# A change to a kernel

A Trainium2 kernel in raw Bass. Each change is traced through the code before it is run; then its result is given, and at the end why.

## The inputs

From the reference program:

~~~python
D_MODEL = 1024
BATCH = 1
SEQ = 512
DEPTH = 2
DEC_BATCH = 8
DEC_SEQ = 4
PAST_LEN = 512
PAGE_SIZE = 128
NSA_HEADS = 16
NSA_KV_HEADS = 4
NSA_GROUP = NSA_HEADS // NSA_KV_HEADS
HEAD_DIM = D_MODEL // NSA_HEADS
NSA_KV_WIDTH = NSA_KV_HEADS * HEAD_DIM
CMP_STRIDE = 16
CMP_BLOCK = 2 * CMP_STRIDE
SEL_BLOCK = 64
TOP_N = 16
WINDOW = 512
Q_BLOCK = 128
ROPE_THETA = 10000.0
NSA_PROJ = NSA_HEADS * HEAD_DIM + 6 * NSA_KV_WIDTH + 3 * NSA_HEADS
GLA_HEADS = 4
GLA_DK = D_MODEL // 2 // GLA_HEADS
GLA_DV = D_MODEL // GLA_HEADS
GLA_GATE_RANK = 16
GLA_GATE_TEMP = 16.0
GLA_CHUNK = 64
GLA_PROJ = 2 * GLA_HEADS * GLA_DK + 2 * GLA_HEADS * GLA_DV + GLA_GATE_RANK
FFN_DIM = 2816
CONV_WIDTH = 3
N_NSA_LAYERS = (DEPTH + 1) // 2
N_GLA_LAYERS = DEPTH // 2
NORM_EPS = 1e-6
NEG_BIG = -1e30
FORCE = 1e6
kernel_name = "nsa_gla_convffn_hybrid_step"
~~~

The reference program's inputs, by name, type and shape:

~~~text
x_prompt: float32 [1, 512, 1024]
x_sample: float32 [8, 4, 1024]
cache_nsa_kv: float32 [1, 40, 128, 4, 4, 64]
state_win_kv: float32 [1, 8, 512, 2, 4, 64]
state_gla: float32 [1, 8, 4, 128, 256]
state_ffn_conv: float32 [2, 8, 2, 2816]
page_table: int32 [8, 4]
norm_gain: float32 [2, 4, 1024]
nsa_w_in: float32 [1, 1024, 2608]
nsa_cmp_pe: float32 [1, 2, 32, 64]
nsa_cmp_w: float32 [1, 2, 32, 64, 64]
nsa_w_o: float32 [1, 1024, 1024]
gla_w_in: float32 [1, 1024, 3088]
gla_w_gate_up: float32 [1, 16, 512]
gla_b_gate: float32 [1, 512]
gla_norm_gain: float32 [1, 256]
gla_w_o: float32 [1, 1024, 1024]
ffn_w_up: float32 [2, 1024, 5632]
ffn_conv_w: float32 [2, 3, 2816]
ffn_conv_b: float32 [2, 2816]
ffn_w_down: float32 [2, 2816, 1024]
~~~

## The kernel

This version passes the check below. Parts that the changes do not touch are left out, as marked.

~~~python
from contextlib import ExitStack, contextmanager
import numpy as np
import concourse.bass as bass
from concourse import mybir
F32 = mybir.dt.float32
F16 = mybir.dt.float16
BF16 = mybir.dt.bfloat16
I32 = mybir.dt.int32
ALU = mybir.AluOpType
ACT = mybir.ActivationFunctionType
AX = mybir.AxisListType
P = 128
D = 1024
KD = D // P
SEQ = 512
DB, DS = 8, 4
SAMP = DB * DS
T = SEQ + SAMP
HALF = T // 2
NT = 5
PAST = 512
PAGE = 128
NPAGE = PAST // PAGE
HEADS, KVH, GRP, DH = 16, 4, 4, 64
# ... lines 25 to 28 left out
GH, DK, DV = 4, 128, 256
GPROJ = 2 * GH * DK + 2 * GH * DV + 16
F = 2816
KF = F // P
SCALE = DH ** -0.5
NEG = -1e30
# ... lines 35 to 41 left out
C_CMPP = C_TRI1 + P
C_NEW = C_CMPP + 4 * 32
C_WIN = C_NEW + DB * 32
C_CMPS = C_WIN + 4
# ... lines 46 to 89 left out
def since(count):
    return max(count, 0) if type(count) is int else count
# ... lines 92 to 101 left out
class Core:
# ... lines 103 to 108 left out
        self.identb = sb("identb", [P, P], BF16)
        self.maskb = sb("maskb", [P, C_COS - C_TRIN], BF16)
# ... lines 111 to 119 left out
        self.ps = ctx.enter_context(nc.psum_tensor("ps", [P, 8, 512], F32))
# ... lines 121 to 137 left out
    def sig(self, name):
        if name not in self.signals:
            self.signals[name] = self.stage_ctx.enter_context(
                self.nc.semaphore(name, num=STAGE_SEMS + len(self.signals)))
        return self.signals[name]
    @contextmanager
    def stage(self):
        with self.nc.Block() as block:
            yield block
        self.nc.all_engine_barrier(sems_to_clear=range(STAGE_SEMS, STAGE_SEMS + len(self.signals)))
        self.stage_ctx.close()
        self.signals.clear()
def load_block(core, sp, seg, i, k, first):
# ... lines 151 to 155 left out
    dst = core.wst[:, k, 0:width].rearrange("p (a c) -> p a c", a=src.shape[1])
# ... lines 157 to 225 left out
    core.stream = [
        (QKV // P, 8 * P, tokens_major(io["nsa_w_in"][0], 0)),
        (KD, 8 * P, features(io["nsa_w_o"][0])), *ffn[0],
        (2 * GH * DK // P, 8 * P, features(io["gla_w_in"][0])),
        (2 * GH * DV // P, 8 * P, tokens_major(io["gla_w_in"][0], 2 * GH * DK)),
        (KD, 8 * P, features(io["gla_w_o"][0])), *ffn[1]]
    core.starts = [sum(s[0] for s in core.stream[:n]) for n in range(len(core.stream))]
def setup(core):
    nc, io = core.nc, core.io
    ps = core.ps
    with ExitStack() as own:
        xtok = core.sb("xtok", [P, NT, D], F32, own)
        rows = core.sb("rows", [20, 2, F], F32, own)
# ... lines 239 to 309 left out
    nc, ps = core.nc, core.ps
# ... lines 311 to 313 left out
        core.sig(n) for n in ("y_scaled", "x_ready", "square_ready", "square_used", "h_ready", "h_hi", "h_lo"))
# ... lines 315 to 390 left out
def token_major(core, seg, dest, roped=None):
    nc, ps = core.nc, core.ps
# ... lines 393 to 397 left out
    with ExitStack() as own:
        swap = core.sb("swap", [P, NT, 256], F32, own) if roped else None
        with core.stage() as block:
# ... lines 401 to 404 left out
            def _(pe):
                def body(i):
                    for g in range(2):
# ... lines 408 to 410 left out
                        for t in range(NT):
                            rows = P if t < 4 else SAMP
# ... lines 413 to 423 left out
            def _(act):
                def body(i):
                    for g in range(2):
                        n = 2 * i + g
                        col = n * 256
                        for t in range(3):
                            tiles = 2 if t < 2 else 1
                            rows = P if t < 2 else SAMP
# ... lines 432 to 479 left out
        self.kcT = core.sb("kcT", [DH, DB + 1, P], F32, ctx)
        self.vcT = core.sb("vcT", [DH, DB + 1, P], F32, ctx)
def compress(core, cmp, units, loads):
    nc, ps = core.nc, core.ps
    turned, moved, summed, shifted, combined, biased = (core.sig(n) for n in (
        "taps_turned", "taps_moved", "chunks_summed", "second_shifted", "blocks_combined", "pe_projected"))
    moved_act = core.sig("taps_moved_act")
    w_in, cleared = core.sig("cmp_w_in"), core.sig("cmp_cleared")
    n_q = len(units) * 16
    with ExitStack() as own:
# ... lines 490 to 494 left out
        bias = core.sb("cmp_bias", [DH, 2], F32, own)
        def move(eng, copy, q, j, signal):
# ... lines 497 to 499 left out
            for par in range(2):
                dst = pairs[j * DH:(j + 1) * DH, q % 2, 0:4 * n].rearrange("p (u a n) -> p u a n", u=2, a=2)[:, :, par]
# ... lines 502 to 590 left out
        self.qs = core.sb("q_sample", [DH, DB, 64], F32, ctx)
        self.qblk = core.sb("q_blocks", [P, DB, 2, 64], F32, ctx)
# ... lines 593 to 595 left out
def attention_inputs(core, at, kk):
    nc, ps, io = core.nc, core.ps, core.io
# ... lines 598 to 600 left out
        core.sig(n) for n in ("qs_turned", "qs_moved", "qblk_zeroed", "gates_turned", "gates_moved"))
    with ExitStack() as own:
# ... lines 603 to 606 left out
        with core.stage() as block:
# ... lines 608 to 612 left out
            def _(pe):
# ... lines 614 to 621 left out
                for t in range(NT):
                    rows = P if t < 4 else SAMP
# ... lines 624 to 643 left out
                for c in range(3):
                    for t in range(DS):
                        rows = slice(64, P) if c == 2 else slice(0, 64)
# ... lines 647 to 653 left out
            def _(act):
                act.wait_ge(core.sig("gate_w_in"), 16)
                act.wait_ge(zeroed, 1)
                act.copy(gwhi[:, :, :], gw[:, :, :]).then_inc(gw_cast, 1)
                for n in range(8):
                    act.wait_ge(keys_turned, n + 1)
                    act.copy(kk[0:DH, n // 4, n % 4, :], ps[0:DH, n % 4, :]).then_inc(keys_hi, 1)
                act.wait_ge(gates_summed, 1)
                act.activation(at.gates[:, 0:4, :], ps[:, 4, 0:192].rearrange("p (t c) -> p t c", c=48),
                               ACT.Exp, scale=-1.0).then_inc(gates_done, 1)
                act.activation(at.gates[0:SAMP, 4, :], ps[0:SAMP, 4, 192:240], ACT.Exp, scale=-1.0).then_inc(gates_done, 1)
            @block.vector
            def _(dve):
                dve.memset(at.gates[:, 4, :], 0.0).then_inc(zeroed, 1)
                dve.memset(at.gate_rows[:, :, :], 0.0).then_inc(zeroed, 1)
                dve.memset(at.qblk[:, :, :, :], 0.0).then_inc(zeroed, 1)
# ... lines 670 to 683 left out
                for g in range(KVH):
                    p0 = (g % 2) * DH
                    dve.tensor_copy(at.qblk[p0:p0 + DH, :, g // 2, g * 16:g * 16 + 16],
                                    at.qs[:, :, g * 16:g * 16 + 16]).then_inc(q_moved, 1)
# ... lines 688 to 698 left out
def prompt_attention(core, at, cmp, kk):
    nc, ps = core.nc, core.ps
# ... lines 701 to 706 left out
     attended, coef_step, parts_taken, parts_added, out_turned, out_hi, out_lo, tables_set) = (
        core.sig(n) for n in names)
# ... lines 709 to 715 left out
    with ExitStack() as own:
# ... lines 717 to 723 left out
        mx, shift = sb("row_max", [P, 2, 2, 4]), sb("shifts", [P, 2, 2, SEQ], BF16)
        pT = sb("prob_T", [P, 2, 4, SEQ])
# ... lines 726 to 731 left out
        with core.stage() as block:
            @block.tensor
            def _(pe):
# ... lines 735 to 741 left out
                def row_scores(g, hh, i):
                    n = 4 * g + hh
                    w = (i + 1) * P
                    for y in range(2):
                        pe.wait_ge(maxed, since(8 * n + 2 * i + y - 1))
# ... lines 747 to 753 left out
                        last.then_inc(scored, 1)
# ... lines 755 to 768 left out
                def body(g):
# ... lines 770 to 787 left out
                    for u in range(U):
                        for q in (qh, ql):
                            last = pe.matmul(ps[:, OUTB, u * 32:u * 32 + 32], q[:, u // 4, (u % 4) * P:(u % 4 + 1) * P],
                                             kcc[:, :], start=False, stop=(u == U - 1 and q is ql))
# ... lines 792 to 807 left out
                    pe.wait_ge(v_staged, 2 * g + 2)
                    for hh in range(4):
# ... lines 810 to 819 left out
                        for i in range(4):
                            pe.wait_ge(exp_done, 4 * n + i + 1)
                            for y in range(2):
                                for j in range(i + 1):
                                    last = pe.matmul(ps[:, OUTB + y, i * VD:(i + 1) * VD],
                                                     pT[:, y, j, i * P:(i + 1) * P], vg[:, j, y, :],
                                                     start=(j == 0), stop=(j == i))
                        last.then_inc(attended, 1)
# ... lines 828 to 831 left out
            def _(act):
                def heads_of_out(g):
                    for a in range(2):
                        act.wait_ge(out_turned, 2 * g + a - 1)
                        act.copy(core.hhi[:, 2 * g + a - 2, 0:SEQ], ps[:, MAXB[a], :]).then_inc(out_hi, 1)
                def body(g):
                    act.wait_ge(cmp_scored, since(g))
                    act.copy(kcc[0:DH, :], cmp.kcT[:, DB, bass.ds(g * 32, 32)]).then_inc(kc_hi, 1)
                    for hh in range(4):
                        act.wait_ge(qT_turned, 4 * g + hh + 1)
                        act.copy(qh[:, hh, :], ps[:, hh, :]).then_inc(q_hi, 1)
# ... lines 843 to 845 left out
                    act.activation(pc[:, :, :], pc[:, :, :], ACT.Exp, scale=SCALE).then_inc(exp_cmp, 1)
                    def expo(hh, j):
                        n = 4 * g + hh
                        act.wait_ge(keys_scored, 4 * n + j + 1)
                        act.wait_ge(attended, since(n))
                        b = (j % 2) * 2
                        act.activation(pT[:, :, j, j * P:SEQ], ps[:, b:b + 2, j * P:SEQ], ACT.Exp, scale=SCALE
# ... lines 853 to 856 left out
                    for a in range(2):
                        act.copy(og[:, :, a * P:(a + 1) * P].rearrange("p i (h d) -> p h i d", d=DH),
# ... lines 859 to 867 left out
            def _(dve):
                dve.memset(onesb[:, :], 1.0).then_inc(tables_set, 1)
                dve.tensor_scalar(nident[:, :], core.identb[:, :], -1.0, None, ALU.mult).then_inc(tables_set, 1)
# ... lines 871 to 877 left out
                def body(g):
                    dve.wait_ge(vc_turned, since(g))
                    dve.tensor_copy(vcx[:, :, :], cmp.vcT[:, DB, bass.ds(g * 32, 32)].unsqueeze(1)
                                    .broadcast_to([DH, 4, 32])).then_inc(vc_staged, 1)
                    dve.wait_ge(kc_hi, g + 1)
                    dve.tensor_tensor(kcc[DH:P, :], cmp.kcT[:, DB, bass.ds(g * 32, 32)], kcc[0:DH, :],
# ... lines 884 to 888 left out
                    for i in range(4):
                        rows = slice(i * 32, i * 32 + 32)
                        dve.tensor_copy(vcz[rows, i, :], ps[rows, OUTB + 1, 0:DH]).then_inc(vc_by_tile, 1)
                    dve.wait_ge(cmp_scored, g + 1)
                    s3 = ps[:, OUTB, :].rearrange("p (u n) -> p u n", n=32)
                    dve.tensor_reduce(mc[:, :], s3, AX.X, ALU.max).then_inc(cmp_step, 1)
                    dve.wait_ge(cmp_step, 5 * g + 1)
                    dve.tensor_scalar(mc[:, :], mc[:, :], NEG / 10, None, ALU.max).then_inc(cmp_step, 1)
                    dve.wait_ge(cmp_step, 5 * g + 2)
                    dve.tensor_tensor(pc[:, :, :], s3, mc[:, :].unsqueeze(2).broadcast_to([P, U, 32]),
# ... lines 899 to 901 left out
                    def shifts(hh, i):
                        n, w = 4 * g + hh, (i + 1) * P
                        dve.wait_ge(attended, since(n - 1))
                        for y in range(2):
                            dve.wait_ge(scored, 8 * n + 2 * i + y + 1)
                            dve.tensor_reduce(mx[:, hh % 2, y, i:i + 1], ps[:, MAXB[y], 0:w], AX.X, ALU.max
                                              ).then_inc(maxed, 1)
                        for y in range(2):
                            dve.wait_ge(maxed, 8 * n + 2 * i + y + 1)
                            dve.tensor_scalar(shift[:, hh % 2, y, i * P:w], nident[:, :], mx[:, hh % 2, y, i:i + 1],
                                              None, ALU.mult).then_inc(shifts_ready, 1)
                    def combine(hh):
                        n = 4 * g + hh
                        dve.wait_ge(attended, n + 1)
# ... lines 916 to 922 left out
                        dve.tensor_tensor(coef[:, :, :], coef[:, :, :],
                                          at.gates[:, 0:4, bass.ds(g * 12 + hh * 3 + 1, 2)].rearrange("p i y -> p y i"),
                                          ALU.mult).then_inc(coef_step, 1)
                        dve.wait_ge(coef_step, 3 * n + 3)
                        dve.tensor_tensor(part[:, hh % 2, :, :, :], both[:, :, :, 0:DH],
                                          coef[:, :, :].unsqueeze(3).broadcast_to([P, 2, 4, DH]), ALU.mult
# ... lines 929 to 932 left out
                    dve.tensor_reduce(sc[:, :], pc[:, :, :], AX.X, ALU.add).then_inc(cmp_step, 1)
# ... lines 934 to 938 left out
                    dve.tensor_tensor(
                        sc[:, :].rearrange("p (h i) -> p h i", i=4), sc[:, :].rearrange("p (h i) -> p h i", i=4),
                        at.gates[:, 0:4, bass.ds(g * 12, 12)].rearrange("p i (h c) -> p h i c", c=3)[:, :, :, 0],
                        ALU.mult).then_inc(cmp_recip, 1)
                    dve.wait_ge(cmp_recip, 3 * g + 3)
                    dve.tensor_tensor(pc[:, :, :], pc[:, :, :], sc[:, :].unsqueeze(2).broadcast_to([P, U, 32]),
                                      ALU.mult).then_inc(cmp_step, 1)
# ... lines 946 to 956 left out
            def _(pool):
                q4 = lambda g: at.qkv[:, 0:4, bass.ds(g * 256, 256)].rearrange("p i (h d) -> p i h d", d=DH)
# ... lines 959 to 964 left out
                pool.memset(vg[:, :, :, DH:VD], 1.0).then_inc(core.sig("ones_set"), 1)
                stage_q(0)
                def body(g):
                    pool.wait_ge(attended, since(4 * g))
                    for y in range(2):
                        v = at.qkv[:, 0:4, bass.ds(g * DH + (VS, VW)[y], DH)]
                        pool.tensor_copy(vg[:, :, y, 0:DH], v).then_inc(v_staged, 1)
                    for hh in range(4):
                        n = 4 * g + hh
                        pool.wait_ge(out_set, 2 * g + 2)
                        pool.wait_ge(parts_taken, n + 1)
                        for y in range(2):
                            o = og[:, :, hh * DH:(hh + 1) * DH]
                            pool.wait_ge(parts_added, since(2 * n + y))
                            pool.tensor_tensor(o, o, part[:, hh % 2, y, :, :], ALU.add).then_inc(parts_added, 1)
                        if hh == 0 and not (type(g) is int and g == KVH - 1):
                            stage_q(g + 1)
                run(pool, KVH, body)
def sample_attention(core, at, cmp):
    nc, ps, io = core.nc, core.ps, core.io
    names = ("page_in", "vc_turned", "vc_moved", "keys_filled", "k_landed", "v_landed0", "v_landed1", "k_turned",
             "kT_moved_dve", "kT_moved_act", "rows_staged", "v_staged", "s_scored", "s_max", "s_exp", "s_sum",
             "s_scaled", "s_turned", "s_moved", "s_attended", "s_out", "s_spread", "s_hi", "s_lo")
    (page_in, vc_turned, vc_moved, keys_filled, k_landed, v_landed0, v_landed1, k_turned, kT_dve, kT_act, staged,
# ... lines 989 to 995 stand in the diff
        kn, vn = sb("k_rows", [P, 2, NPAGE, 256]), sb("v_rows", [P, 2, 2, NPAGE, 256])
        kTb = sb("kT_batch", [P, 2, 2, T])
        qst, qcs, vcs = sb("q_stage", [P, 2, 64]), sb("qc_stage", [DH, P]), sb("vc_stage", [P, 2, DH])
        prob, pcs = sb("s_prob", [P, T]), sb("s_pcmp", [64, P])
        pT, pcT = sb("s_probT", [P, 5, P]), sb("s_pcmpT", [P, 64])
        mx2, mx = sb("s_max2", [P, 2]), sb("s_mx", [P, 2])
        sums, coef = sb("s_sums", [P, 2]), sb("s_coef", [P, 2])
        vc = sb("vc", [P, DB, DH])
        outs, oT = sb("s_outs", [P, DB, 64]), sb("s_oT", [P, KD, SAMP])
        with core.stage() as block:
            @block.sync
            def _(sp):
                sp.dma_start(pages[:, :], io["page_table"].rearrange("(o b) n -> o (b n)", o=1)).then_inc(
                    page_in, 16)
                sp.wait_ge(page_in, 16)
                def body(i):
                    for par in range(2):
                        b = 2 * i + par
                        ids = [sp.value_load(pages[0:1, bass.ds(b * NPAGE + n, 1)], min_val=0,
                                             max_val=io["cache_nsa_kv"].shape[1] - 1) for n in range(NPAGE)]
                        sp.wait_ge(k_turned, since(4 * b))
# ... lines 1017 to 1030 stand in the diff
                for b in range(DB):
                    last = pe.transpose(ps[:, 7, b * DH:(b + 1) * DH], cmp.vcT[:, b, :], core.ident[0:DH, 0:DH])
                last.then_inc(vc_turned, 1)
                def turn_keys(b):
                    pe.wait_ge(k_landed, 16 * 5 * (b + 1))
                    pe.wait_ge(kT_dve, since(2 * b))
                    pe.wait_ge(kT_act, since(2 * b))
                    for y in range(2):
                        for u in range(2):
                            for n in range(NPAGE):
# ... lines 1041 to 1076 stand in the diff
                            for y in range(2):
                                c = y * 64 + u * 32
                                for n in range(4):
                                    pe.matmul(out, vn[:, par, y, n, u * P:(u + 1) * P], pT[:, n, c:c + 32],
                                              start=(y == 0 and n == 0), stop=False)
                                v = (VS, VW)[y] + u * P
                                pe.matmul(out, at.qkv[0:SAMP, 4, v:v + P], pT[0:SAMP, 4, c:c + 32],
                                          start=False, stop=False)
# ... lines 1085 to 1093 stand in the diff
                def move_keys(b):
                    for u in range(2):
                        act.wait_ge(k_turned, 4 * b + 3 + u)
                        act.wait_ge(scored, since(b))
                        act.copy(kTb[:, 1, u, 0:PAST], ps[:, 2 + u, :]).then_inc(kT_act, 1)
                def body(i):
                    for par in range(2):
                        b = 2 * i + par
                        act.wait_ge(maxed, 5 * b + 5)
# ... lines 1103 to 1115 stand in the diff
                act.copy(core.hhi[:, :, SEQ:T], oT[:, :, :]).then_inc(s_hi, 1)
            @block.vector
            def _(dve):
                dve.memset(sums[:, :], 1.0).then_inc(keys_filled, 1)
                dve.memset(mx[:, :], 0.0).then_inc(keys_filled, 1)
                dve.memset(qcs[:, :], 0.0).then_inc(keys_filled, 1)
                dve.tensor_copy(kTb[:, :, :, PAST:T], at.kTn[:, :, :, :]).then_inc(keys_filled, 1)
                dve.wait_ge(vc_turned, 1)
# ... lines 1124 to 1129 stand in the diff
                        dve.wait_ge(scored, since(b))
                        dve.tensor_copy(kTb[:, 0, u, 0:PAST], ps[:, u, :]).then_inc(kT_dve, 1)
# ... lines 1132 to 1148 stand in the diff
                        dve.reciprocal(coef[:, :], coef[:, :]).then_inc(summed, 1)
                        dve.wait_ge(summed, 3 * b + 2)
                        dve.tensor_tensor(coef[:, :], coef[:, :], at.gate_rows[:, b, :], ALU.mult).then_inc(summed, 1)
# ... lines 1152 to 1168 stand in the diff
                        src = outs[(g % 2) * DH:(g % 2) * DH + DH, :, g * 16:g * 16 + 16].rearrange(
                            "p b (a c t) -> p c a b t", a=2, c=2)[:, c]
                        dst = oT[c * DH:c * DH + DH, 2 * g:2 * g + 2, :].rearrange("p a (b t) -> p a b t", t=DS)
                        dve.tensor_copy(dst, src).then_inc(spread, 1)
                dve.wait_ge(s_hi, 1)
                dve.tensor_tensor(core.hlo[:, :, SEQ:T], oT[:, :, :], core.hhi[:, :, SEQ:T], ALU.subtract).then_inc(s_lo, 1)
def features_to_y(core, seg, moving, parts, epilogue=None):
    nc, ps = core.nc, core.ps
    first = core.starts[seg]
    n_tiles = core.stream[seg][0] // parts
    kt = core.stream[seg][1] // P
    per = 4 // parts
    y_taken, y_sq, y_added, cleared = core.sig("y_taken"), core.sig("y_squared"), core.sig("ssq_added"), core.sig("ssq_cleared")
    hi, lo = moving
    extra = epilogue or {}
    with core.stage() as block:
        @block.sync
        def _(sp):
            load_stage(core, sp, seg, first)
            if "sync" in extra:
                extra["sync"](sp)
        @block.tensor
        def _(pe):
            if "tensor" in extra:
                extra["tensor"](pe)
            def body(i):
                for k in range(4):
# ... lines 1196 to 1201 left out
                    for h in range(2):
                        cols = slice(h * HALF, (h + 1) * HALF)
                        last = product(pe, ps[:, bank + h, 0:HALF], [(a, part * kt + a) for a in range(kt)],
# ... lines 1205 to 1222 left out
        def _(dve):
# ... lines 1224 to 1227 left out
            def body(i):
                for j in range(per):
                    m = i * per + j
                    dve.wait_ge(core.w_used, first + (m + 1) * parts)
                    dve.tensor_copy(core.yT[:, m, :].rearrange("p (h c) -> p h c", h=2),
                                    ps[:, (j % 2) * 2:(j % 2) * 2 + 2, 0:HALF]).then_inc(y_taken, 1)
# ... lines 1234 to 1243 left out
GW = 2 + SEQ + DB * (DS + 2)
def ffn_up(core, l, seg, ghi, glo, kept):
    nc, ps = core.nc, core.ps
# ... lines 1247 to 1249 left out
    with ExitStack() as own:
# ... lines 1251 to 1254 left out
        later = lambda x: x.rearrange("p (b j) -> p b j", j=DS + 2)
        with core.stage() as block:
# ... lines 1257 to 1260 left out
            def _(pe):
                def body(i):
                    for k in range(4):
# ... lines 1264 to 1270 left out
                        for h in range(2):
                            cols = slice(h * HALF, (h + 1) * HALF)
                            last = product(pe, ps[:, 4 * q + 2 * val + h, 0:HALF], [(a, a) for a in range(KD)],
# ... lines 1274 to 1278 left out
            def _(act):
                act.wait_ge(cleared, 1)
                def body(i):
                    for q in range(2):
# ... lines 1283 to 1286 left out
                        act.copy(gate[:, q, 2:2 + HALF], ps[:, 4 * q, 0:HALF]).then_inc(gate_in, 1)
                        act.copy(gate[:, q, 2 + HALF:2 + SEQ], ps[:, 4 * q + 1, 0:SEQ - HALF]).then_inc(gate_in, 1)
                        act.copy(later(gate[:, q, 2 + SEQ:GW])[:, :, 2:],
                                 ps[:, 4 * q + 1, SEQ - HALF:HALF].rearrange("p (b t) -> p b t", t=DS)).then_inc(gate_in, 1)
                        act.copy(later(gate[:, q, 2 + SEQ:GW])[:, :, 0:2],
# ... lines 1292 to 1298 left out
                        act.copy(ghi[:, m, :], gp[:, q, :]).then_inc(g_hi, 1)
                run(act, KF // 2, body)
            @block.vector
            def _(dve):
                dve.memset(gate[:, :, 0:2], 0.0).then_inc(cleared, 1)
                def body(i):
                    for q in range(2):
# ... lines 1306 to 1309 left out
                        dve.tensor_scalar(cv[:, q, :], gate[:, q, 0:GW - 2], tap(0), tap(3), ALU.mult, ALU.add).then_inc(conv, 1)
                        for j in (1, 2):
                            dve.wait_ge(conv, 3 * m + j)
                            dve.scalar_tensor_tensor(cv[:, q, :], gate[:, q, j:GW - 2 + j], tap(j), cv[:, q, :],
                                                     ALU.mult, ALU.add).then_inc(conv, 1)
# ... lines 1315 to 1317 left out
                        for out, a, v in (
                                (gp[:, q, 0:HALF], ge[:, q, 0:HALF], ps[:, 4 * q + 2, 0:HALF]),
                                (gp[:, q, HALF:SEQ], ge[:, q, HALF:SEQ], ps[:, 4 * q + 3, 0:SEQ - HALF]),
                                (gp[:, q, SEQ:T].rearrange("p (b t) -> p b t", t=DS), later(ge[:, q, SEQ:])[:, :, 2:],
                                 ps[:, 4 * q + 3, SEQ - HALF:HALF].rearrange("p (b t) -> p b t", t=DS))):
                            dve.tensor_tensor(out, a, v, ALU.mult).then_inc(prod, 1)
                run(dve, KF // 2, body)
            @block.gpsimd
            def _(pool):
                def body(i):
                    for q in range(2):
# ... lines 1329 to 1331 left out
                        pool.tensor_copy(kept[:, m, 2:18].rearrange("p (b j) -> p b j", j=2),
                                         later(gate[:, q, 2 + SEQ:GW])[:, :, DS:]).then_inc(keep, 1)
# ... lines 1334 to 1338 left out
def ffn(core, l, seg):
    io, ps = core.io, core.ps
    with ExitStack() as own:
# ... lines 1342 to 1344 left out
        rows = core.sb("kept_rows", [18, F], F32, own)
        ffn_up(core, l, seg, ghi, glo, kept)
        k_turned, k_moved = core.sig("kept_turned"), core.sig("kept_moved")
        core.conv_out = core.sig("conv_rows_out")
# ... lines 1349 to 1355 left out
        def move(dve):
            for j in range(n):
                dve.wait_ge(k_turned, j + 1)
                w = min(512, F - 512 * j)
                dve.tensor_copy(rows[:, 512 * j:512 * j + w], ps[0:18, 4 + j % 4, 0:w]).then_inc(k_moved, 1)
        def out(sp):
            sp.wait_ge(k_moved, n)
            sp.dma_start(io["out_ffn_p"][l, 0], rows[0:2, :]).then_inc(core.conv_out, 16)
            sp.dma_start(io["out_ffn_s"][l].rearrange("b j f -> (b j) f"), rows[2:18, :]).then_inc(core.conv_out, 16)
# ... lines 1365 to 1373 left out
def gla_heads(core, gla, seg):
    nc, ps, io = core.nc, core.ps, core.io
# ... lines 1376 to 1380 left out
    with ExitStack() as own:
# ... lines 1382 to 1384 left out
        bias = core.sb("gate_bias", [P, GH], F32, own)
# ... lines 1386 to 1388 left out
        with core.stage() as block:
# ... lines 1390 to 1431 left out
            def _(act):
                act.wait_ge(small_in, 64)
                act.copy(gwhi[:, :, :], gw[:, :, :]).then_inc(cast, 1)
                act.wait_ge(low, 1)
                act.copy(gla.ng[:, :], ps[:, 6, 0:DV]).then_inc(low_taken, 1)
                act.wait_ge(low, 2)
                act.copy(lowT[:, :].rearrange("p (h c) -> p h c", h=2), ps[0:16, 4:6, 0:HALF]).then_inc(low_taken, 1)
                for t in range(GH):
                    act.wait_ge(z_ready, t + 1)
                    act.activation(z[:, t, :].rearrange("p (h c) -> p h c", h=2), ps[:, 4:6, 0:HALF],
                                   ACT.Identity, bias=bias[:, t:t + 1]).then_inc(z_taken, 1)
                def body(i):
                    for k in range(4):
                        act.wait_ge(core.w_used, first + 4 * i + k + 1)
                        act.copy(gla.qk[:, 4 * i + k, :].rearrange("p (h c) -> p h c", h=2),
                                 ps[:, (k % 2) * 2:(k % 2) * 2 + 2, 0:HALF]).then_inc(taken, 1)
# ... lines 1448 to 1450 left out
                act.activation(gla.cum[:, :, :], gla.cum[:, :, :], ACT.Exp).then_inc(steps, 1)
                act.wait_ge(steps, 2)
                act.activation(gla.cum[:, :, :], gla.cum[:, :, :], ACT.Ln, bias=1.0).then_inc(steps, 1)
            @block.vector
            def _(dve):
# ... lines 1456 to 1459 left out
                dve.scalar_tensor_tensor(gla.cum[:, :, :], z[:, :, :], -1.0, z[:, :, :], ALU.mult, ALU.min).then_inc(steps, 1)
# ... lines 1461 to 1463 left out
                for h in range(GH):
                    dve.tensor_tensor_scan(gla.cum[:, h, :], core.const[:, C_SEG:C_SEG + T], z[:, h, :], 0.0,
                                           ALU.mult, ALU.add).then_inc(steps, 1)
# ... lines 1467 to 1473 left out
def gla_core(core, gla, o):
    nc, ps, io = core.nc, core.ps, core.io
# ... lines 1476 to 1480 left out
    core.states_out = states_out
    with ExitStack() as own:
# ... lines 1483 to 1488 left out
        S = sb("g_S", [P, C, DV])
# ... lines 1490 to 1496 left out
        with core.stage() as block:
            @block.sync
            def _(sp):
                def body(h):
# ... lines 1501 to 1504 left out
                    sp.dma_start(s0[:, :, :], src[h] if type(h) is int else
                                 src[bass.ds(h, 1)].rearrange("o k b v -> (o k) b v")).then_inc(s0_in, 16)
                    sp.wait_ge(s_new, 8 * h + 8)
                    dst = io["out_gla_s"][0].rearrange("b h k v -> h k b v")
# ... lines 1509 to 1511 left out
                    dst = io["out_gla_p"][0, 0]
# ... lines 1513 to 1518 left out
            def _(pe):
                def body(h):
# ... lines 1521 to 1534 left out
                    pe.wait_ge(out_taken, since(3 * h))
# ... lines 1536 to 1563 left out
            def _(act):
                def body(h):
                    act.wait_ge(prod, since(5 * h))
                    act.activation(e[:, 2, :], gla.cum[:, h, :], ACT.Exp, scale=1 / 16).then_inc(exped, 1)
                    act.wait_ge(diff, 5 * h + 5)
                    act.activation(e[:, 3, :], d[:, 1, :], ACT.Exp, scale=1 / 16).then_inc(exped, 1)
                    act.activation(e[:, 0, :], d[:, 0, :], ACT.Exp, scale=1 / 16).then_inc(exped, 1)
                    act.activation(e[:, 1, :], d[:, 0, :], ACT.Exp, scale=-1 / 16).then_inc(exped, 1)
                    act.wait_ge(turned, 2 * h + 1)
                    act.wait_ge(kv, since(h))
                    act.copy(kend[:, 0:C, :], ps[:, 0, :].rearrange("p (c k) -> p c k", k=P)).then_inc(kend_ready, 1)
                    for n in range(3):
                        if n == 0:
                            act.wait_ge(core.sig("s0_read"), h + 1)
                            src, rows, t0, nt = ps[0:SAMP, 6, 256:512], SAMP, 4, 1
                        else:
                            act.wait_ge(out, 2 * h + n)
                            src, rows, t0, nt = ps[:, 3 + n, :], P, 2 * n - 2, 2
                        dst = o[0:rows, t0:t0 + nt, bass.ds(h * DV, DV)]
                        act.copy(dst, src.rearrange("p (a c) -> p a c", c=DV)).then_inc(out_taken, 1)
                        act.wait_ge(out_taken, 3 * h + n + 1)
                        for t in range(t0, t0 + nt):
                            act.activation(sqs[0:rows, :], o[0:rows, t, bass.ds(h * DV, DV)], ACT.Square,
                                           accum_out=gla.sumsq[0:rows, t, bass.ds(h, 1)]).then_inc(core.sig("squared"), 1)
# ... lines 1588 to 1655 left out
def gla_finish(core, gla, o):
    nc, ps = core.nc, core.ps
# ... lines 1658 to 1660 left out
    with core.stage() as block:
# ... lines 1662 to 1681 left out
        def _(dve):
# ... lines 1683 to 1686 left out
            for i in range(NT):
                rows = P if i < 4 else SAMP
# ... lines 1689 to 1701 left out
def write_y(core):
    nc, ps, io = core.nc, core.ps, core.io
    turned, moved_a, moved_d = core.sig("y_turned"), core.sig("y_moved_act"), core.sig("y_moved_dve")
    y_out = [core.sig("y_out0"), core.sig("y_out1")]
    with ExitStack() as own:
        yt = core.sb("y_rows", [P, 2, D], F32, own)
        with core.stage() as block:
            @block.tensor
            def _(pe):
                for i in range(NT):
                    rows = P if i < 4 else SAMP
# ... lines 1713 to 1718 left out
            def mover(eng, copy, half, moved):
                for i in range(NT):
                    rows = P if i < 4 else SAMP
# ... lines 1722 to 1731 left out
            def _(sp):
                for i in range(NT):
                    rows = P if i < 4 else SAMP
                    sp.wait_ge(moved_a, i + 1)
                    sp.wait_ge(moved_d, i + 1)
                    dst = io["out_y_p"][0, i * P:(i + 1) * P, :] if i < 4 else \
# ... lines 1738 to 1746 left out
    core.rows_out = core.lasting("cache_rows_out")
    core.prompt_rows_out = core.lasting("prompt_rows_out")
# ... lines 1749 to 1757 left out
def program(nc, io):
    with ExitStack() as ctx:
        core = Core(nc, io, ctx)
# ... lines 1761 to 1765 left out
        with ExitStack() as nsa:
            cmp = Compressed(core, nsa)
            with ExitStack() as own:
# ... lines 1769 to 1772 left out
                def loads(sp):
# ... lines 1774 to 1776 left out
                    for b in range(DB):
                        for n in range(NPAGE):
                            page = sp.value_load(pages[0:1, b * NPAGE + n:b * NPAGE + n + 1], min_val=0,
# ... lines 1780 to 1832 left out
def kernel(**inputs):
# ... lines 1834 to 1839 left out
    for name in _INS + ["consts"]:
        a = constants() if name == "consts" else _np.ascontiguousarray(inputs[name])
        arrays[f"in_{name}"] = a
        io[name] = nc.dram_tensor(f"in_{name}", a.shape, _mybir.dt.from_np(a.dtype), kind="ExternalInput").ap()
    for name, shape in _OUTS:
        io[name] = nc.dram_tensor(name, shape, _mybir.dt.from_np(_np.dtype("float32")), kind="ExternalOutput").ap()
# ... lines 1846 to 1848 left out
~~~

## The check

Each version is built for the chip and then run in the instruction-level simulator with its race detector on. The run must end, and the outputs must be finite and agree with the reference within bounds. A version can fail by a data race, a semaphore race, a deadlock, NaN or inf, wrong values, a read of memory that it has not written, or a refusal by the build. The simulator fills memory that was never written with NaN and refuses most reads of bytes that still belong to an earlier tile.

## Change 1, to the kernel above

~~~diff
--- before.py
+++ after.py
@@ -989,7 +989,9 @@
      v_staged, scored, maxed, exped, summed, scaled, turned, moved, attended, out_taken, spread, s_hi, s_lo) = (
         core.sig(n) for n in names)
     v_landed = (v_landed0, v_landed1)
+    moved_act = core.sig("s_moved_act")
     trin0 = C_TRIN
+    before_end = lambda b, n: not (type(b) is int and b + n >= DB)
     with ExitStack() as own:
         sb = lambda n, s: core.sb(n, s, F32, own)
         pages = core.sb("pages", [1, DB * NPAGE], I32, own)
@@ -1017,14 +1019,16 @@
                         pool_kv = io["cache_nsa_kv"][0]
                         win = io["state_win_kv"][0, b] if type(b) is int else \
                             io["state_win_kv"][0, bass.ds(b, 1)].rearrange("o t s g d -> (o t) s g d")
+                        rows = [pool_kv[bass.ds(p, 1)].rearrange("o t s g d -> (o t) s (g d)") for p in ids]
                         for n in range(NPAGE):
-                            page = pool_kv[bass.ds(ids[n], 1)].rearrange("o t s g d -> (o t) s (g d)")
-                            sp.dma_start(kn[:, 0, n, :], page[:, 2, :]).then_inc(k_landed, 16)
-                            if n == 0:
-                                sp.wait_ge(attended, since(b - 1))
-                            sp.dma_start(vn[:, par, 0, n, :], page[:, 3, :]).then_inc(v_landed[par], 16)
-                        for y, dst, s in ((0, kn[:, 1, :, :], k_landed), (1, vn[:, par, 1, :, :], v_landed[par])):
-                            sp.dma_start(dst, win[:, y].rearrange("(n p) g d -> p n (g d)", p=P)).then_inc(s, 16)
+                            sp.dma_start(kn[:, 0, n, :], rows[n][:, 2, :]).then_inc(k_landed, 16)
+                        sp.dma_start(kn[:, 1, :, :], win[:, 0].rearrange("(n p) g d -> p n (g d)", p=P)
+                                     ).then_inc(k_landed, 16)
+                        sp.wait_ge(attended, since(b - 1))
+                        for n in range(NPAGE):
+                            sp.dma_start(vn[:, par, 0, n, :], rows[n][:, 3, :]).then_inc(v_landed[par], 16)
+                        sp.dma_start(vn[:, par, 1, :, :], win[:, 1].rearrange("(n p) g d -> p n (g d)", p=P)
+                                     ).then_inc(v_landed[par], 16)
                 run(sp, DB // 2, body)
             @block.tensor
             def _(pe):
@@ -1041,36 +1045,40 @@
                                 last = pe.transpose(ps[:, y * 2 + u, n * P:(n + 1) * P],
                                                     kn[:, y, n, u * P:(u + 1) * P], core.ident)
                             last.then_inc(k_turned, 1)
+                def score(b):
+                    pe.wait_ge(staged, 2 * b + 2)
+                    pe.wait_ge(kT_dve, 2 * b + 2)
+                    pe.wait_ge(kT_act, 2 * b + 2)
+                    pe.wait_ge(exped, since(2 * b))
+                    for y in range(2):
+                        rows = slice(y * 64, y * 64 + 64)
+                        for h in range(2):
+                            for u in range(2):
+                                pe.matmul(ps[rows, 4 + h, 0:HALF], qst[:, u, :],
+                                          kTb[:, y, u, h * HALF:(h + 1) * HALF], start=(u == 0), stop=False)
+                    pe.matmul(ps[:, 4, 0:DS], core.identb[:, :],
+                              core.maskb[:, C_WIN - trin0:C_WIN - trin0 + DS], start=False, stop=True)
+                    pe.matmul(ps[:, 5, HALF - 32:HALF], core.identb[:, :],
+                              core.maskb[:, bass.ds(b * 32 + C_NEW - trin0, 32)], start=False, stop=True)
+                    pe.matmul(ps[:, 4, HALF:HALF + P], core.identb[:, :],
+                              core.maskb[:, C_CMPS - trin0:C_CMPS - trin0 + P], start=True, stop=False)
+                    pe.matmul(ps[:, 4, HALF:HALF + P], qcs[:, :], cmp.kcT[:, b, :], start=False, stop=True
+                              ).then_inc(scored, 1)
                 def body(i):
                     for par in range(2):
                         b = 2 * i + par
-                        pe.wait_ge(staged, 2 * b + 2)
-                        pe.wait_ge(kT_dve, 2 * b + 2)
-                        pe.wait_ge(kT_act, 2 * b + 2)
-                        for y in range(2):
-                            rows = slice(y * 64, y * 64 + 64)
-                            for h in range(2):
-                                for u in range(2):
-                                    pe.matmul(ps[rows, 4 + h, 0:HALF], qst[:, u, :],
-                                              kTb[:, y, u, h * HALF:(h + 1) * HALF], start=(u == 0), stop=False)
-                        pe.matmul(ps[:, 4, 0:DS], core.identb[:, :],
-                                  core.maskb[:, C_WIN - trin0:C_WIN - trin0 + DS], start=False, stop=True)
-                        pe.matmul(ps[:, 5, HALF - 32:HALF], core.identb[:, :],
-                                  core.maskb[:, bass.ds(b * 32 + C_NEW - trin0, 32)], start=False, stop=True)
-                        pe.matmul(ps[:, 6, 0:P], core.identb[:, :],
-                                  core.maskb[:, C_CMPS - trin0:C_CMPS - trin0 + P], start=True, stop=False)
-                        pe.matmul(ps[:, 6, 0:P], qcs[:, :], cmp.kcT[:, b, :], start=False, stop=True).then_inc(scored, 1)
-                        if not (type(b) is int and b == DB - 1):
-                            turn_keys(b + 1)
                         pe.wait_ge(scaled, 2 * b + 2)
                         for n in range(4):
                             last = pe.transpose(ps[:, 7, n * P:(n + 1) * P], prob[:, n * P:(n + 1) * P], core.ident)
                         last.then_inc(turned, 1)
                         pe.transpose(ps[0:32, 6, P:2 * P], prob[:, SEQ:T], core.ident)
                         pe.transpose(ps[:, 6, 2 * P:2 * P + 64], pcs[:, :], core.ident[0:64, 0:64]).then_inc(turned, 1)
+                        if before_end(b, 1):
+                            score(b + 1)
                         pe.wait_ge(moved, 2 * b + 2)
-                        pe.wait_ge(core.sig("s_moved_act"), b + 1)
+                        pe.wait_ge(moved_act, b + 1)
                         pe.wait_ge(v_staged, b + 1)
+                        pe.wait_ge(out_taken, since(b))
                         pe.wait_ge(v_landed[par], 16 * 5 * (i + 1))
                         for u in range(2):
                             out = ps[:, 6, 384 + u * 32:416 + u * 32]
@@ -1085,9 +1093,12 @@
                             last = pe.matmul(out, vcs[:, :, :].rearrange("p a d -> p (a d)"),
                                              pcT[:, u * 32:u * 32 + 32], start=False, stop=True)
                         last.then_inc(attended, 1)
-                        pe.wait_ge(out_taken, b + 1)
+                        if before_end(b, 2):
+                            turn_keys(b + 2)
                 pe.wait_ge(vc_moved, 1)
                 turn_keys(0)
+                score(0)
+                turn_keys(1)
                 run(pe, DB // 2, body)
             @block.scalar
             def _(act):
@@ -1103,13 +1114,13 @@
                         act.wait_ge(turned, since(2 * b))
                         act.activation(prob[:, :].rearrange("p (h c) -> p h c", h=2), ps[:, 4:6, 0:HALF], ACT.Exp,
                                        bias=mx[:, 0:1], scale=SCALE, accum_out=sums[:, 0:1]).then_inc(exped, 1)
-                        act.activation(pcs[:, :], ps[0:64, 6, 0:P], ACT.Exp, bias=mx[0:64, 1:2], scale=SCALE,
+                        act.activation(pcs[:, :], ps[0:64, 4, HALF:HALF + P], ACT.Exp, bias=mx[0:64, 1:2], scale=SCALE,
                                        accum_out=sums[0:64, 1:2]).then_inc(exped, 1)
-                        if not (type(b) is int and b == DB - 1):
+                        if before_end(b, 1):
                             move_keys(b + 1)
                         act.wait_ge(turned, 2 * b + 2)
                         act.wait_ge(attended, since(b))
-                        act.copy(pT[:, 0:4, :], ps[:, 7, :].rearrange("p (n r) -> p n r", n=4)).then_inc(core.sig("s_moved_act"), 1)
+                        act.copy(pT[:, 0:4, :], ps[:, 7, :].rearrange("p (n r) -> p n r", n=4)).then_inc(moved_act, 1)
                 move_keys(0)
                 run(act, DB // 2, body)
                 act.wait_ge(spread, 8)
@@ -1124,6 +1135,13 @@
                 dve.tensor_copy(vc[:, :, :], ps[:, 7, :].rearrange("p (b d) -> p b d", d=DH)).then_inc(vc_moved, 1)
                 dve.wait_ge(vc_moved, 1)
                 dve.wait_ge(keys_filled, 4)
+                def stage(b):
+                    dve.wait_ge(scored, since(b))
+                    dve.tensor_copy(qst[:, :, :], at.qblk[:, b, :, :]).then_inc(staged, 1)
+                    dve.tensor_copy(qcs[:, 0:64], at.qs[:, b, :]).then_inc(staged, 1)
+                def take_out(b):
+                    dve.wait_ge(attended, b + 1)
+                    dve.tensor_copy(outs[:, b, :], ps[:, 6, 384:448]).then_inc(out_taken, 1)
                 def move_keys(b):
                     for u in range(2):
                         dve.wait_ge(k_turned, 4 * b + 1 + u)
@@ -1132,17 +1150,22 @@
                 def body(i):
                     for par in range(2):
                         b = 2 * i + par
-                        dve.wait_ge(scored, since(b))
-                        dve.tensor_copy(qst[:, :, :], at.qblk[:, b, :, :]).then_inc(staged, 1)
-                        dve.tensor_copy(qcs[:, 0:64], at.qs[:, b, :]).then_inc(staged, 1)
                         dve.wait_ge(scored, b + 1)
                         dve.tensor_reduce(mx2[:, :], ps[:, 4:6, 0:HALF], AX.X, ALU.max).then_inc(maxed, 1)
-                        dve.tensor_reduce(mx[0:64, 1:2], ps[0:64, 6, 0:P], AX.X, ALU.max).then_inc(maxed, 1)
+                        dve.tensor_reduce(mx[0:64, 1:2], ps[0:64, 4, HALF:HALF + P], AX.X, ALU.max).then_inc(maxed, 1)
                         dve.wait_ge(maxed, 5 * b + 2)
                         dve.tensor_reduce(mx[:, 0:1], mx2[:, :], AX.X, ALU.max).then_inc(maxed, 1)
-                        dve.tensor_scalar(mx[0:64, 1:2], mx[0:64, 1:2], NEG / 10, -SCALE, ALU.max, ALU.mult).then_inc(maxed, 1)
+                        dve.tensor_scalar(mx[0:64, 1:2], mx[0:64, 1:2], NEG / 10, -SCALE, ALU.max, ALU.mult
+                                          ).then_inc(maxed, 1)
                         dve.wait_ge(maxed, 5 * b + 3)
                         dve.tensor_scalar(mx[:, 0:1], mx[:, 0:1], -SCALE, None, ALU.mult).then_inc(maxed, 1)
+                        if before_end(b, 1):
+                            stage(b + 1)
+                        if not (type(b) is int and b == 0):
+                            take_out(b - 1)
+                        dve.wait_ge(attended, since(b))
+                        dve.tensor_copy(vcs[:, :, :], vc[:, b, :].unsqueeze(1).broadcast_to([P, 2, DH])
+                                        ).then_inc(v_staged, 1)
                         dve.wait_ge(exped, 2 * b + 2)
                         dve.tensor_scalar(coef[:, :], sums[:, :], 1e-30, None, ALU.max).then_inc(summed, 1)
                         dve.wait_ge(summed, 3 * b + 1)
@@ -1152,17 +1175,15 @@
                         dve.wait_ge(summed, 3 * b + 3)
                         dve.tensor_scalar(prob[:, :], prob[:, :], coef[:, 0:1], None, ALU.mult).then_inc(scaled, 1)
                         dve.tensor_scalar(pcs[:, :], pcs[:, :], coef[0:64, 1:2], None, ALU.mult).then_inc(scaled, 1)
-                        if not (type(b) is int and b == DB - 1):
+                        if before_end(b, 1):
                             move_keys(b + 1)
-                        dve.wait_ge(attended, since(b))
-                        dve.tensor_copy(vcs[:, :, :], vc[:, b, :].unsqueeze(1).broadcast_to([P, 2, DH])).then_inc(v_staged, 1)
                         dve.wait_ge(turned, 2 * b + 2)
                         dve.tensor_copy(pT[0:32, 4, :], ps[0:32, 6, P:2 * P]).then_inc(moved, 1)
                         dve.tensor_copy(pcT[:, :], ps[:, 6, 2 * P:2 * P + 64]).then_inc(moved, 1)
-                        dve.wait_ge(attended, b + 1)
-                        dve.tensor_copy(outs[:, b, :], ps[:, 6, 384:448]).then_inc(out_taken, 1)
+                stage(0)
                 move_keys(0)
                 run(dve, DB // 2, body)
+                take_out(DB - 1)
                 dve.wait_ge(out_taken, DB)
                 for g in range(KVH):
                     for c in range(2):
~~~

### Trace

1. The diff, hunk by hunk:
 - Names: `moved_act` binds the existing semaphore `s_moved_act`, and `before_end(b, n)` is added.
 - SP: the K loads (`kn`, `k_landed`) are all issued first, then the `attended` wait, then the V loads (`vn`, `v_landed[par]`).
 - PE: `score(b)` becomes a function. Compressed scores move from bank 6, columns 0:128, to bank 4, columns 272:400. `score(b+1)` is issued after the transposes of b, and `turn_keys(b+2)` after the output of b. The `out_taken` wait moves ahead of the output matmuls as `since(b)`. The prologue is `turn_keys(0)`, `score(0)`, `turn_keys(1)`.
 - ACT: `pcs` is read from bank 4, and names change.
 - DVE: `stage` and `take_out` become functions. `stage(b+1)`, `take_out(b-1)` and the `vcs` copy move between the maxima and the `exped` wait. `stage(0)` leads, and `take_out(DB - 1)` ends.

2. Shapes. T = 544 and HALF = 272, so `ps[:, 4, HALF:HALF + P]` is columns 272..399 of 512: inside one 2 KiB bank and disjoint from the scores at 0..271. The operands are the same as before. `ps[0:64, 4, 272:400]` is one PSUM input of a DVE reduce, and legal for ACT as well.

3. Does the `start=True` of the compressed group spoil the scores in bank 4? The Trainium skill's PSUM page states that the first matmul clears written bits, not data, over the bank and the quadrants written. The score group ends first: rows 0-63, rows 64-127, then the window mask with `stop=True` into columns 0:4, whose bits are still set. Only afterwards does `pe.matmul(ps[:, 4, HALF:HALF + P], core.identb...start=True` clear the bits. The `qcs` matmul then adds at 272..399, where bits were just set. Nothing later accumulates into columns 0:272 before the next start. The sums stand.

4. Can `score(b+1)` overwrite banks 4 and 5 while they are read? It waits `exped >= 2b+2`, so both exps of b are complete. Those exps waited `maxed >= 5b+5`, so DVE's reduces are complete too. At b=0, `score(1)` waits exped 2; at b=6, `score(7)` waits 14. Closed by the `exped` wait.

5. Operands of `score(b+1)`. `stage(b+1)` writes `qst` and `qcs` after `scored >= b+1`, so `score(b)` has read them, and PE waits `staged >= 2b+4`. `stage(0)` stands after `keys_filled >= 4`, which covers the zeros in `qcs[:, 64:128]` and the `kTb` tail. `move_keys(b+1)` waits `scored >= b+1` before writing `kTb`, on both engines. `score(b+1)` waits kT_dve and kT_act >= 2b+4.

6. Bank 6. During `score(b+1)`, DVE may copy `pT[0:32, 4]` and `pcT` from bank 6; the score no longer writes there, so that overlap is harmless. Output matmuls of b wait `moved >= 2b+2`, so those copies are done. The removed wait `out_taken >= b+1` is the delicate part: transposes of b+1 write `ps[0:32, 6, ...]` while `take_out(b)` reads bank 6. What orders them? PE first waits `scaled >= 2b+4`. On DVE, `take_out(b)` comes in body b+1 before the `exped` wait, the three coefficient steps and the scalings that raise `scaled`. The skill's PSUM page gives VectorE's queue as strict FIFO. The copy also has several intervening DVE ops with waits between. So scaled 2b+4 implies the copy is complete. For b=0: `take_out(0)` is in body 1, and PE's transposes of 1 wait scaled 4. The later `out_taken >= b` before the output matmuls covers the same columns again.

7. Bank 7 and the probability buffers. Transposes of b+1 into bank 7 follow PE's wait `moved_act >= b+1`, so ACT's read of it is finished. ACT writes `pT[:, 0:4]` after `attended >= b`; DVE writes `pT[0:32, 4]`, `pcT` and `vcs` after its own `attended >= b`, now earlier in the body. `prob` and `pcs` are rewritten after `turned >= 2b`. `sums` is safe by the same chain, since the coefficients precede `scaled`, which precedes `turned`. `mx` is rewritten only after DVE's `exped` wait.

8. Banks 0-3 and SP. `turn_keys(b+2)` waits both kT counts at 2b+4, which `score(b+1)` already met. `kn` is single: SP's batch b+2 waits `k_turned >= 4b+8`, met when `turn_keys(b+1)` ends, and PE asks `k_landed >= 80(b+3)`. Five DMAs of 16 per batch give 80, and the next batch's increments come only after the turns that followed PE's wait. `vn[:, par]` for b+2 is loaded after `attended >= b+1`, so batch b has been read; `v_landed[par]` is then also past its wait. Hoisting the page views changes no address.

9. Deadlock by hand. SP loads K0 and V0. PE turns 0 (k_turned 4). DVE has staged 0 and moves banks 0,1; ACT moves 2,3. `score(0)` gives scored 1. SP then loads K1 (k_turned 4), and `turn_keys(1)` finds kT counts 2 and k_landed 160. DVE b=0: maxima, `stage(1)`, no take_out, vcs, exped 2, scaled 2, `move_keys(1)` with k_turned 5,6 present. ACT does `move_keys(1)` with 7,8. PE transposes, `score(1)`, output 0 on moved 2, moved_act 1, v_staged 1, out_taken 0; attended 1; `turn_keys(2)`.
 Middle, b=3: `take_out(2)` needs attended 3, whose matmuls need moved 6 and moved_act 3, both from body 2. SP for batch 5 issues K after k_turned 20, given by `turn_keys(4)` after output 2, and needs no attended count before K.
 End: b=6 skips `turn_keys(8)` but runs `score(7)`; b=7 skips `score`, `stage` and `move_keys`. `take_out(7)` waits attended 8, then out_taken 8 holds. No cycle.

10. Loop forms. `run` lies in left-out lines. The passing code's `b == DB - 1` test and `since(b - 1)` both call for plain integers at the ends. On that reading `before_end(b, 2)` is false only in i=3 (b=6,7), and `b == 0` occurs only in i=0, so both guards fall in integer trips. A symbolic middle i uses `b - 1` and `b + 1` as indices from 1 to 6.

11. Forecast: no fault is met. The riskiest new access is PE's transposes into bank 6 against `take_out` of the previous batch, closed by `pe.wait_ge(scaled, 2 * b + 2)` with `take_out(b - 1)` placed ahead of the scalings on DVE. The residual doubt is the hidden `run`.

Verdict before the run: it passes the check (chance of passing: 86 in 100).

### Result

The version passed the check.

## Why change 1 passed

A near version failed with a data race:

~~~text
PsumBankConflict: PSUM bank conflict (core 0): DVE READ(ps) and the earlier PE WRITE(ps) both use PSUM bank 6, partitions 0-31, and nothing orders them: the earlier instruction is PE instruction #3284 and engine DVE is only synchronized with PE instructions through #3273.
Prior Instruction I-6985 :  PE Matmult out=[dt.float32@ps_set+3072:[[4096, 128], [1, 128]]] in=[dt.bfloat16@maskb_set+644:[[772, 128], [1, 128]], dt.bfloat16@identb_set:[[128, 128], [1, 128]]] start_tensor_calc=True stop_tensor_calc=False tile_size=(128, 128) tile_position=(0, 0) 
[cut]
~~~

From that version to this one:

~~~diff
--- before.py
+++ after.py
@@ -1061,7 +1061,7 @@
                     pe.matmul(ps[:, 5, HALF - 32:HALF], core.identb[:, :],
                               core.maskb[:, bass.ds(b * 32 + C_NEW - trin0, 32)], start=False, stop=True)
-                    pe.matmul(ps[:, 6, 0:P], core.identb[:, :],
+                    pe.matmul(ps[:, 4, HALF:HALF + P], core.identb[:, :],
                               core.maskb[:, C_CMPS - trin0:C_CMPS - trin0 + P], start=True, stop=False)
-                    pe.matmul(ps[:, 6, 0:P], qcs[:, :], cmp.kcT[:, b, :], start=False, stop=True
+                    pe.matmul(ps[:, 4, HALF:HALF + P], qcs[:, :], cmp.kcT[:, b, :], start=False, stop=True
                               ).then_inc(scored, 1)
                 def body(i):
@@ -1115,5 +1115,5 @@
                         act.activation(prob[:, :].rearrange("p (h c) -> p h c", h=2), ps[:, 4:6, 0:HALF], ACT.Exp,
                                        bias=mx[:, 0:1], scale=SCALE, accum_out=sums[:, 0:1]).then_inc(exped, 1)
-                        act.activation(pcs[:, :], ps[0:64, 6, 0:P], ACT.Exp, bias=mx[0:64, 1:2], scale=SCALE,
+                        act.activation(pcs[:, :], ps[0:64, 4, HALF:HALF + P], ACT.Exp, bias=mx[0:64, 1:2], scale=SCALE,
                                        accum_out=sums[0:64, 1:2]).then_inc(exped, 1)
                         if before_end(b, 1):
@@ -1153,5 +1153,5 @@
                         dve.wait_ge(scored, b + 1)
                         dve.tensor_reduce(mx2[:, :], ps[:, 4:6, 0:HALF], AX.X, ALU.max).then_inc(maxed, 1)
-                        dve.tensor_reduce(mx[0:64, 1:2], ps[0:64, 6, 0:P], AX.X, ALU.max).then_inc(maxed, 1)
+                        dve.tensor_reduce(mx[0:64, 1:2], ps[0:64, 4, HALF:HALF + P], AX.X, ALU.max).then_inc(maxed, 1)
                         dve.wait_ge(maxed, 5 * b + 2)
                         dve.tensor_reduce(mx[:, 0:1], mx2[:, :], AX.X, ALU.max).then_inc(maxed, 1)
~~~

The change issues `score(b + 1)` right after the transposes of b, while DVE still has to run `dve.tensor_copy(pT[0:32, 4, :], ps[0:32, 6, P:2 * P])` and the `pcT` copy out of bank 6. DVE orders those copies only by `dve.wait_ge(turned, 2 * b + 2)`, and the matmuls of `score(b + 1)` come after that increment. In the near version the compressed scores still went to `ps[:, 6, 0:P]`, so such a matmul and a DVE read shared bank 6 with no order. Its message names exactly this kind of pair: the prior instruction is a `maskb` by `identb` matmul of 128 columns with `start_tensor_calc=True`, element 3072 of a row of `ps` (6 * 512), so bank 6; the message gives partitions 0-31. The DVE read is cut off; likely it is the `pT` copy.

The rule, from the message and the PSUM page, is that two engines may not use one bank and quadrant unordered, even at disjoint columns. Here the line `pe.matmul(ps[:, 4, HALF:HALF + P], ...` moves the write to bank 4, whose readers in batch b (two reduces, two exps) are complete before `pe.wait_ge(exped, since(2 * b))` lets the next score begin. The later bank 6 writers, the output matmuls, wait `moved` at 2b+2. Columns 272 to 399 fit the 512 of the bank, and the group's `start=True` follows the finished scores.

On a chip. No chip run of this version is shown, and a pass in the simulator leaves that open.

The trace in hindsight. The forecast was right. Step 6 decided it, with step 4: the score no longer writes bank 6 while DVE copies from it, and `exped` closes bank 4. Recounted: columns 272..399, `exped` 2 and 14, `k_landed` 80 per batch and `k_turned` 20 agree with the code.

Step 11 calls the transposes against `take_out` "The riskiest new access". That is a judgement about this version, in which the score no longer writes bank 6; the near run shows that with the compressed scores left in bank 6, the score of b+1 against DVE's bank 6 copies of b was the pair that failed.

Step 10 rested on the left-out `run`; the pass settles that doubt for the simulator. Step 9's words that batch 5 "needs no attended count before K" hold only for the waits of batch 5 itself: SP issues in order, so the V loads of batch 4, with their wait for `attended` 3, stand before those K loads. Output 2 raises that count before `turn_keys(4)`, so there is still no cycle. No false number was found.

To carry over. When matmuls of the next batch are issued earlier, list every PSUM bank they write and check that each other engine's read of that bank, at any column, is awaited before them.
